# A change to a kernel

A Trainium2 kernel in raw Bass for eight cores. Each change is traced through the code before it is run; then its result is given, and at the end why.

## The inputs

From the reference program:

~~~python
D_MODEL = 1024
BATCH = 1
SEQ = 1024
DEPTH = 1
CTX_LEN = 256
GRID_W = 64
MLA_HEADS = 16
QK_NOPE = 64
QK_ROPE = 32
V_DIM = 64
Q_LORA = 256
KV_LORA = 128
ROPE_PAIRS = QK_ROPE // 4
ROPE_BASE = 10000.0
Q_BLOCK = 128
ATTN_SCALE = (QK_NOPE + QK_ROPE) ** -0.5
D_INNER = 2 * D_MODEL
SSM_HEAD_DIM = 64
SSM_HEADS = D_INNER // SSM_HEAD_DIM
SSM_GROUPS = 8
D_STATE = 128
D_CONV = 5
CHUNK = 128
CONV_DIM = D_INNER + 2 * SSM_GROUPS * D_STATE
D_FF = 4 * D_MODEL
N_MOD = 6
EPS = 1e-6
IN_SPLITS = (Q_LORA, KV_LORA, QK_ROPE, D_INNER, CONV_DIM, 2 * SSM_HEADS, D_MODEL, D_MODEL)
D_IN_PROJ = Q_LORA + KV_LORA + QK_ROPE + D_INNER + CONV_DIM + 2 * SSM_HEADS + 2 * D_MODEL
kernel_name = "hybrid_mla_ssd_dit_block"
~~~

The reference program's inputs, by name, type and shape, before any split over the cores:

~~~text
x: float32 [1, 1024, 1024]
c: float32 [1, 1024]
ctx: float32 [1, 256, 1024]
c_ctx: float32 [1024]
norm1_g: float32 [1, 1024]
norm2_g: float32 [1, 1024]
w_mod: float32 [1, 1024, 6144]
b_mod: float32 [1, 6144]
w_in: float32 [1, 1024, 8672]
q_a_g: float32 [1, 256]
w_uq: float32 [1, 256, 1536]
kv_a_g: float32 [1, 128]
w_ukv: float32 [1, 128, 2048]
qk_q_g: float32 [1, 96]
qk_k_g: float32 [1, 96]
conv_w: float32 [1, 5, 4096]
conv_b: float32 [1, 4096]
dt_bias: float32 [1, 2, 32]
a_log: float32 [1, 2, 32]
d_skip: float32 [1, 2, 32]
ssm_norm_g: float32 [1, 2048]
w_proj_a: float32 [1, 1024, 1024]
w_proj_b: float32 [1, 2048, 1024]
w_out: float32 [1, 1024, 1024]
w_mlp1: float32 [1, 1024, 4096]
w_mlp2: float32 [1, 4096, 1024]
~~~

## The kernel

This version passes the check below. Parts that the changes do not touch are left out, as marked.

~~~python
from contextlib import ExitStack
import numpy as np
import concourse.bass as bass
from concourse import mybir
F32 = mybir.dt.float32
F32R = mybir.dt.float32r
ALU = mybir.AluOpType
ACT = mybir.ActivationFunctionType
AX_X = mybir.AxisListType.X
CORES = 8
P = 128
D = 1024
KD = D // P
NLAT, NCTX = 1024, 256
NTOK = NLAT + NCTX
LT, CT = NLAT // P, NCTX // P
NT = LT + CT
OWN = CT
# ... lines 19 to 24 stand in the diff
QL, KVL = 256, 128
DI = 2 * D
SH, GROUPS, DS = 32, 8, 128
R = SH // GROUPS
HP = DI // SH
GC = DI // GROUPS
TAPS = 5
PAD = TAPS // 2
# ... lines 33 to 40 left out
COL_C = COL_B + GROUPS * DS
COL_DT = COL_C + GROUPS * DS
COL_GA = COL_DT + 2 * SH
# ... lines 44 to 47 left out
K_IDENT, K_MASKS, K_EDGE, K_SCAN = 0, P, 5 * P, 5 * P + 2 * NT * PAD
K_ALL = K_SCAN + NT * 2
def bcast(ap, *shape):
    return ap.to_broadcast([ap.shape[0], *shape])
class Chain:
    def __init__(self, eng, sem):
        self.eng, self.sem, self.n = eng, sem, 0
# ... lines 55 to 65 left out
    def sem(self, name):
        return self.nc.alloc_semaphore(name=name)
def root(pool, step, out, squares, width, minus_half):
    step(pool.tensor_scalar(squares, squares, 1.0 / width, EPS, ALU.mult, ALU.add))
    return pool.tensor_tensor(out, squares, minus_half[:, 0:out.shape[-1]], ALU.pow)
def split(eng, lo, raw, hi):
    return eng.tensor_tensor(lo, raw, hi, ALU.subtract)
# ... lines 73 to 76 left out
RANGES = tuple((t, t + 2) for t in range(0, NT, 2))
# ... lines 78 to 81 left out
def norm_in(k, block, keep, hH, hL, hown, load_more, raw, raw_in):
# ... lines 83 to 85 left out
    with ExitStack() as st:
        sb = lambda n, s, dt=F32: k.sb(st, n, s, dt)
        sem = lambda n: k.sem("n_" + n)
# ... lines 89 to 100 left out
        ps = k.banks(st, "ps_norm")
# ... lines 102 to 131 left out
        def _(pe):
# ... lines 133 to 151 left out
            def turn_rows(b):
                pe.wait_ge(row_ok, b + 1)
                if b == 0:
                    pe.wait_ge(sel_ok, 1)
                for c in range(4):
                    j = 4 * b + c
                    ins = pe.matmul(ps[:, 2, 2 * j:2 * j + 2], mrow[:, b % 2, c * P:(c + 1) * P], sel[:], start=True, stop=True)
                ins.then_inc(mod_turned, 1)
# ... lines 160 to 186 left out
        def _(dve):
# ... lines 188 to 190 left out
            dve.tensor_reduce(sel[:], ident.rearrange("p (j s) -> p s j", j=P // QUAD)[:, 0:2], AX_X, ALU.add).then_inc(sel_ok, 1)
# ... lines 192 to 209 left out
            dve.tensor_tensor(s, s, bcast(n1[:].unsqueeze(2), KD, 2), ALU.mult).then_inc(mod_ok, 1)
# ... lines 211 to 245 left out
        def rounded(act, r):
# ... lines 247 to 250 left out
            if r == own:
                act.activation(hown[:, :, PAD:PAD + P], h[:, :, OWN % 2 * P:(OWN % 2 + 1) * P], ACT.Copy).then_inc(own_ok, 1)
            if r == after:
                c0 = (OWN + 1) % 2 * P
                act.activation(hown[:, :, PAD + P:], h[:, :, c0:c0 + PAD], ACT.Copy).then_inc(own_ok, 1)
            if r == before:
                act.activation(hown[:, :, 0:PAD], h[:, :, 2 * P - PAD:], ACT.Copy).then_inc(own_ok, 1)
            act.activation(hH[:, :, columns(r)], h, ACT.Copy).then_inc(hi_ok, 1)
# ... lines 259 to 276 left out
XW_RING = 4
# ... lines 278 to 281 left out
SEG_ALL = TURN_ALL = (0, 1, 2)
# ... lines 283 to 298 left out
def ssd_params(k, st):
    sb = lambda n, s: k.sb(st, n, s)
    return ([sb(n, [P, 2 * SH]) for n in ("bias", "nega")]
            + [sb("skip2", [P, 2, SH]), sb("conv", [P, GROUPS, 4, TAPS + 1]), sb("gains", [P, GROUPS, 2]), sb("gT", [P, 3]), sb("gr", [P, ROPE])])
# ... lines 303 to 309 left out
def ssd(k, block, norm, params, par_in, keep, hH, hL, hown, cqT, ckvT, kr, uT, raw, raw_in, wH, wL):
    nc, io, last = k.nc, k.io, Handed()
# ... lines 312 to 316 left out
    scan = const[:, K_SCAN:K_ALL]
    N = NT * 2 * SH
    with ExitStack() as st:
        sb = lambda n, s, dt=F32: k.sb(st, n, s, dt)
        sem = lambda n: k.sem("s_" + n)
        xw = sb("xw", [P, XW_RING, 2 * GC])
        tk = sb("tk", [P, NT, GC + DS])
        wc = sb("wc", [P, KD, P])
        ones = sb("ones", [P, P])
        skip = sb("skip", [P, SH])
        W = sb("W", [P, NT, 2, SH])
        DT, EA = (sb(n, [P, 2, SH]) for n in ("DT", "EA"))
        DA = [sb(n, [P, 2, SH], F32R) for n in ("DAH", "DAL")]
# ... lines 330 to 334 left out
        H = sb("H", [P, 2 * GC])
        EC = sb("EC", [P, R * P])
        both = sb("both", [P, 2, R * P])
        sr = [sb(n, [P, 2, R * P], F32R) for n in ("srH", "srL")]
        cbm = ones
        xo = sb("xo_s", [P, GC])
        t1 = sb("t1", [P, 2, GC])
        xd = sb("xd", [P, GC])
        zs = sb("zs", [P, 2, GC])
        u = sb("u", [P, GC])
        ss = sb("ss_s", [P, 3, 2 * NT + 1])
        ssu = sb("ss_u", [P, 3])
        ps = k.banks(st, "ps_ssd")
        v, m, e, l, u_t, dA = (tk[:].rearrange("p t n -> p (t n)")[:, j * N:(j + 1) * N] for j in range(6))
        cs = xw[:].rearrange("p s n -> p (s n)")[:, 0:NT * KV_W].rearrange("p (t n) -> p t n", t=NT)
        cq = xw[:].rearrange("p s n -> p (s n)")[:, NT * KV_W:NT * KV_W + QL]
# ... lines 351 to 353 left out
        junk = t1[:, 0]
        wc_in, rope_in, hi_ok, lo_ok, first_used = sem("wc_in"), sem("rope_in"), sem("hi_ok"), sem("lo_ok"), sem("first_used")
        ring_mm, ring_ev, dt_ev = sem("ring_mm"), sem("ring_ev"), sem("dt_ev")
        turn_mm, turn_ev = sem("turn_mm"), sem("turn_ev")
# ... lines 358 to 364 stand in the diff
        chain_v, chain_a, chain_p = sem("chain_v"), sem("chain_a"), sem("chain_p")
        h = (hH, hL)
        w = (wH, wL)
        def piece(i, k_rows):
            return [t[:, i % FRONT_SPLIT].rearrange("p (k n) -> p k n", k=k_rows) for t in w]
        def wait_piece_used(eng, i):
            if i == 0:
                eng.wait_ge(first_used, 1)
            elif i < SMALL_ITEMS:
                eng.wait_ge(ring_mm, NT)
            elif i < SMALL_ITEMS + CQ_ITEMS:
# ... lines 376 to 379 left out
                    eng.wait_ge(ring_mm, job_of(g, j, len(SEGS) - 1) + 1)
                else:
                    eng.wait_ge(z_mm, g + 1)
        def per_head(ap, n=R):
# ... lines 384 to 389 stand in the diff
        def _(sp):
            def load(i):
                sp.wait_ge(lo_ok, i - FRONT_RAW + 1)
                sp.dma_start(raw[:, i % FRONT_RAW], io["w_front"][i]).then_inc(raw_in[i % FRONT_RAW], 16)
            for i in range(FRONT_RAW, SMALL_ITEMS + CQ_ITEMS):
                load(i)
            for g in range(GROUPS):
# ... lines 397 to 406 left out
        def _(pe):
# ... lines 408 to 425 left out
            def small():
                last = len(RANGES) - 1
                for r, (t0, t1) in enumerate(RANGES):
# ... lines 429 to 431 left out
                    for t in (t0, t1 - 1):
                        ring(t)
                        if r < last or t == t0:
                            for a, b in SMALL_PARTS[:2]:
                                small_part(t, a, b)
                        if t == t0 and r < last:
                            norm.turn_pair(r + 1)
                    norm.wait_split(pe, r)
                    if r < last:
# ... lines 441 to 459 left out
            def stream(g, ct, segs=SEG_ALL):
                i = item_of(g, ("xs0", "xs1", "B")[ct])
                pe.wait_ge(lo_ok, i + 1)
                wp = piece(i, KD)
                for seg in segs:
                    tok, width = SEGS[seg]
                    o = ring(job_of(g, ct, seg))
                    for kk in range(KD):
                        for a, b in PARTS:
                            ins = pe.matmul(o[:, 0:width], wp[a][:, kk], h[b][:, kk, tok:tok + width],
                                            start=kk == 0 and (a, b) == PARTS[0], stop=kk == KD - 1 and (a, b) == PARTS[-1])
                    ins.then_inc(ring_mm, 1)
# ... lines 472 to 477 left out
            def z_own(g):
                if g >= 1:
                    pe.wait_ge(z_ev, g)
                    pe.wait_ge(cbm_ok, g)
                for half, what in enumerate(("z0", "z1")):
# ... lines 483 to 485 left out
                    for kk in range(KD // 2):
                        k_all = half * KD // 2 + kk
                        for a, b in PARTS:
                            ins = pe.matmul(ps[:, 3, 0:GC], h[a][:, k_all, OWN * P:(OWN + 1) * P], wp[b][:, kk],
# ... lines 490 to 500 left out
            def decays():
# ... lines 502 to 504 left out
                for d, (end, own) in enumerate(((SLOW, UP), (SUP, LOW))):
                    pe.matmul(ps[:, 6 + d, 0:NT * SH], masks[:, end], three(dA)[:, :, d], start=True, stop=False)
                    pe.matmul(ps[:, 6 + d, 0:NT * SH], ones[:], three(u_t)[:, :, d], start=False, stop=True)
                    pe.matmul(ps[:, 6 + d, NT * SH:(NT + 1) * SH], masks[:, own], three(dA)[:, OWN, d], start=True, stop=True).then_inc(dec_mm, 1)
            def turn_rows(g, ct, cuts=TURN_ALL):
                what = ("xs0", "xs1", "B")[ct]
                pe.wait_ge(xb_ok, 4 * g + ct + 1)
                row = cv[:, (3 * g + ct) % 2]
                for j in cuts:
                    t0, t1_ = TURN_CUTS[j]
                    o = turn_bank(what, g, j)
                    for t in range(t0, t1_):
                        ins = pe.transpose(o[:, (t - t0) * P:(t - t0 + 1) * P], row[:, t * P:(t + 1) * P], ident)
                    ins.then_inc(turn_mm, 1)
            def state(g, begin=0, end=len(STATE_TILES)):
                if g >= 1 and begin == 0:
                    pe.wait_ge(t1_ok, g)
                for n in range(begin, end):
                    t = STATE_TILES[n]
                    if n == 0 or t in (TURN_CUTS[1][0], TURN_CUTS[2][0]):
# ... lines 525 to 546 stand in the diff
                ins.then_inc(yo_mm, 1)
            def own_y(g):
                pe.wait_ge(ec_ok, g + 1)
                pe.wait_ge(xo_ok, g + 1)
                for r in range(R):
                    ins = pe.matmul(ps[:, 7, r * P:(r + 1) * P], EC[:, r * P:(r + 1) * P], xo[:, r // 2 * P:(r // 2 + 1) * P], start=True, stop=True)
                ins.then_inc(y_mm, 1)
            def turn_u(g):
# ... lines 555 to 561 left out
            for g in range(GROUPS):
                stream(g, 0, (0, 1))
                if g >= 2:
                    turn_u(g - 2)
                if g >= 1:
                    turn_rows(g - 1, 2, (0, 1))
                stream(g, 0, (2,))
                if g >= 1:
                    turn_rows(g - 1, 2, (2,))
                    state(g - 1, 0, STATE_FIRST)
                stream(g, 1, (0,))
                if g >= 1:
                    state(g - 1, STATE_FIRST)
                stream(g, 1, (1, 2))
                if g == 0:
# ... lines 577 to 586 stand in the diff
                    z_own(g)
                c_own(g)
                if g >= 1:
                    own_y(g - 1)
                turn_rows(g, 1, (0, 1))
# ... lines 592 to 598 stand in the diff
            def hi(i):
                act.wait_ge(raw_in[i % FRONT_RAW], 16 * (i // FRONT_RAW + 1))
                if i >= FRONT_SPLIT:
                    wait_piece_used(act, i - FRONT_SPLIT)
                act.activation(wH[:, i % FRONT_SPLIT], raw[:, i % FRONT_RAW], ACT.Copy).then_inc(hi_ok, 1)
            def rows_in(g, ct, segs=SEG_ALL):
                for seg in segs:
# ... lines 606 to 610 left out
                    act.activation(pre[:, tok // P:(tok + width) // P, PAD:PAD + P],
                                   ps[:, n % 3, 0:width].rearrange("p (t n) -> p t n", n=P), ACT.Copy).then_inc(ring_ev, 1)
            def c_in(g):
                n = job_of(g, 3)
                act.wait_ge(ring_mm, n + 1)
                if g >= 1:
# ... lines 617 to 626 stand in the diff
                act.activation(row, row, ACT.Silu).then_inc(xb_ok, 1)
            def turned(*job):
                n = TURN[job]
                act.wait_ge(turn_mm, n + 1)
                return ps[:, 4 + n % 2]
            def rows_turned(g, ct, cuts=TURN_ALL):
                what = ("xs0", "xs1", "B")[ct]
                if g == 0 and ct == 0:
                    act.wait_ge(tab_ok, 1)
                if g >= 1 and ct == 0:
                    act.wait_ge(xd_ok, g)
                if g >= 1 and ct == 2:
                    act.wait_ge(st_mm, len(STATE_TILES) * g)
                for j in cuts:
                    t0, t1_ = TURN_CUTS[j]
                    o = turned(what, g, j)
                    act.activation(tk[:, t0:t1_, ct * P:(ct + 1) * P], o[:, 0:(t1_ - t0) * P].rearrange("p (t n) -> p t n", n=P),
                                   ACT.Copy).then_inc(turn_ev, 1)
# ... lines 645 to 650 left out
            def compressed_norm():
                step(act.activation(junk, cq, ACT.Square, accum_out=ss[:, 0, 2 * NT:]))
                for cols, width in ((slice(0, NT), KVL), (slice(NT, 2 * NT), ROPE), (slice(2 * NT, 2 * NT + 1), QL)):
                    step(act.activation(ss[:, 1, cols], ss[:, 0, cols], ACT.Ln, bias=eps[:], scale=1.0 / width))
                act.activation(ss[:, 2], ss[:, 1], ACT.Exp, scale=-0.5).then_inc(rs_c, 1)
            def compressed_out():
                for j in range(3):
                    o = turned("ckv", 0, j)
                    n_kv = min(4, NT - 4 * j)
                    ins = act.activation(ckvT[:, 4 * j * P:(4 * j + n_kv) * P], o[:, 0:n_kv * P], ACT.Copy, scale=gT[:, 2:3])
                    for c in range(4 - n_kv):
                        ins = act.activation(cqT[:, c], o[:, (n_kv + c) * P:(n_kv + c + 1) * P], ACT.Copy, scale=gT[:, c:c + 1])
                    ins.then_inc(turn_ev, 1)
            def tables():
                for d in range(2):
                    act.wait_ge(dec_mm, d + 1)
                    act.activation(W[:, :, d], ps[:, 6 + d, 0:NT * SH].rearrange("p (c h) -> p c h", c=NT), ACT.Exp)
                    act.activation(EA[:, d], ps[:, 6 + d, NT * SH:(NT + 1) * SH], ACT.Exp).then_inc(act_ok, 1)
            def own_decay(g):
                act.wait_ge(seg_mm, g + 1)
                if g >= 1:
                    act.wait_ge(y_mm, g)
                act.activation(EC[:], ps[:, 7], ACT.Exp).then_inc(e_ok, 1)
# ... lines 674 to 678 left out
            def u_out(g):
                o = turned("u", g, 0)
                for c in range(2):
                    ins = act.activation(uT[:, 2 * g + c], o[:, c * P:(c + 1) * P], ACT.Copy, scale=gains[:, g, c:c + 1])
                ins.then_inc(turn_ev, 1)
            def z_in(g):
# ... lines 685 to 687 left out
                act.activation(zs[:, g % 2], ps[:, 3, 0:GC], ACT.Silu).then_inc(z_ev, 1)
# ... lines 689 to 711 left out
            act.activation(cq, ps[:, JOB_CQ % 3, 0:QL], ACT.Copy).then_inc(ring_ev, 1)
# ... lines 713 to 719 left out
            for g in range(GROUPS):
# ... lines 721 to 734 left out
                    compressed_out()
                silu(g, 0)
                rows_in(g, 1)
# ... lines 738 to 748 stand in the diff
                    hi(item_of(g + 1, "xs0"))
                c_in(g)
                rows_turned(g, 1, (0, 1))
                z_in(g)
                rows_turned(g, 1, (2,))
                if g + 1 < GROUPS:
# ... lines 755 to 760 left out
            last.rows_turned, last.own_decay, last.own_norm, last.u_out, last.state_out = rows_turned, own_decay, own_norm, u_out, state_out
        @block.vector
        def _(dve):
            step = Chain(dve, chain_v)
            four = lambda a: a.rearrange("p (c d h) -> p c d h", c=NT, d=2)
            def small_out(t):
# ... lines 767 to 769 left out
                dve.tensor_tensor(v[:, t * 2 * SH:(t + 1) * 2 * SH], o[:, KV_W:KV_W + 2 * SH], bias[:], ALU.add).then_inc(dt_ev, 1)
            def tables_first():
# ... lines 772 to 779 left out
                dve.tensor_tensor(skip[:], skip2[:, 0], skip2[:, 1], ALU.add)
                dve.wait_ge(act_ok, 2)
                step(dve.tensor_scalar(u_t, e, 1.0, -1.0, ALU.add, ALU.add))
                step(dve.tensor_scalar(v, u_t, 0.0, None, ALU.is_equal))
                step(dve.tensor_tensor(u_t, u_t, v, ALU.add))
                step(dve.reciprocal(u_t, u_t))
                dve.wait_ge(act_ok, 3)
                step(dve.tensor_tensor(l, l, v, ALU.add))
                step(dve.tensor_tensor(l, l, e, ALU.mult))
                step(dve.tensor_tensor(l, l, u_t, ALU.mult))
                step(dve.tensor_tensor(m, l, m, ALU.add))
                step(dve.tensor_tensor(dA.rearrange("p (c h) -> p c h", c=NT), m.rearrange("p (c h) -> p c h", c=NT),
                                       bcast(nega[:].unsqueeze(1), NT, 2 * SH), ALU.mult))
                step(dve.tensor_tensor(per_head(e, 2 * NT), per_head(dA, 2 * NT), bcast(scan.unsqueeze(2), 2 * NT, SH), ALU.mult))
                step(dve.memset(u_t, 0.0))
                total, over = four(e), four(u_t)
                fwd = [t for t in reversed(STATE_TILES)]
                bwd = [t for t in STATE_TILES if t > OWN] + [0, 1]
                for n in range(1, len(STATE_TILES)):
                    for d, order in enumerate((fwd, bwd)):
                        ins = dve.tensor_tensor(over[:, order[n], d], over[:, order[n - 1], d], total[:, order[n - 1], d], ALU.add)
# ... lines 801 to 804 left out
            def compressed_scale():
                dve.wait_ge(rs_c, 1)
                dve.tensor_tensor(cs[:, :, 0:KVL], cs[:, :, 0:KVL], bcast(ss[:, 2, 0:NT].unsqueeze(2), NT, KVL), ALU.mult)
                dve.tensor_scalar(cq, cq, ss[:, 2, 2 * NT:], None, ALU.mult).then_inc(sc_ok, 1)
                step(dve.tensor_tensor(kr[:], cs[:, :, KVL:], bcast(ss[:, 2, NT:2 * NT].unsqueeze(2), NT, ROPE), ALU.mult))
                step(dve.tensor_tensor(kr[:], kr[:], bcast(gr[:].unsqueeze(1), NT, ROPE), ALU.mult))
# ... lines 811 to 813 left out
                for hf in range(2):
                    step(dve.tensor_tensor(halves(kb)[:, :, hf], halves(kr[:, CT:])[:, :, 1 - hf], halves(rope[:, 1])[:, :, hf], ALU.mult))
                step(dve.tensor_tensor(kr[:, CT:], ka, kb, ALU.add))
            def tables_last():
# ... lines 818 to 824 stand in the diff
                    if g >= 1:
                        dve.wait_ge(yo_mm, g)
                    out, tap_at = cvC[:], lambda j: preC[:, j:j + P]
                else:
# ... lines 829 to 835 left out
                cw = conv[:, g, ct]
                step(dve.tensor_scalar(out, tap_at(0), cw[:, 0:1], cw[:, TAPS:TAPS + 1], ALU.mult, ALU.add))
                for tap in range(1, TAPS):
                    ins = dve.scalar_tensor_tensor(out, tap_at(tap), cw[:, tap:tap + 1], out, ALU.mult, ALU.add)
# ... lines 840 to 845 stand in the diff
                    dve.wait_ge(ec_ok, g)
                dve.tensor_copy(cbm[:], ps[:, 3, GC:GC + P]).then_inc(cbm_ok, 1)
            def own_coefficients(g):
                dve.wait_ge(cbm_ok, g + 1)
                dve.wait_ge(e_ok, g + 1)
                dve.wait_ge(mix_ok, g + 1)
                step(dve.tensor_tensor(EC[:], EC[:], both[:, 0], ALU.mult))
                dve.tensor_tensor(per_head(EC[:]), per_head(EC[:]), bcast(cbm[:].unsqueeze(1), R, P), ALU.mult).then_inc(ec_ok, 1)
# ... lines 854 to 856 left out
                for d in range(2):
                    ins = dve.tensor_tensor(per_head(t1[:, d]), per_head(ps[:, 6, d * GC:(d + 1) * GC]),
                                            bcast(EA[:, d, g * R:(g + 1) * R].unsqueeze(2), R, HP), ALU.mult)
                ins.then_inc(t1_ok, 1)
            def own_gated(g):
# ... lines 862 to 866 left out
                dve.tensor_tensor(quads(u[:]), y_cols(ps[:, 7]), quads(xd[:]), ALU.add).then_inc(y_read, 1)
                dve.wait_ge(y_read, g + 1)
                dve.wait_ge(z_ev, g + 1)
                dve.tensor_tensor(u[:], u[:], zs[:, g % 2], ALU.mult).then_inc(u_ok, 1)
            def own_scaled(g):
# ... lines 872 to 887 left out
            dve.memset(pre[:, 0, 0:PAD], 0.0)
            dve.memset(pre[:, 1, PAD + P:], 0.0).then_inc(pads, 1)
            tables_first()
            compressed_scale()
# ... lines 892 to 897 stand in the diff
                convolve(g, 1)
                if g >= 1:
                    own_coefficients(g - 1)
                convolve(g, 2)
                if g >= 1:
                    own_gated(g - 1)
# ... lines 904 to 910 stand in the diff
            def lo(i):
                pool.wait_ge(hi_ok, i + 1)
                split(pool, wL[:, i % FRONT_SPLIT], raw[:, i % FRONT_RAW], wH[:, i % FRONT_SPLIT]).then_inc(lo_ok, 1)
            def halos(g, ct):
# ... lines 915 to 917 left out
                last, first, n = slice(P, P + PAD), slice(PAD, 2 * PAD), NT - 1
                pool.tensor_tensor(pre[:, CT + 1:, 0:PAD], pre[:, CT:n, last], edge[:, 0, CT + 1:], ALU.mult)
                pool.tensor_tensor(pre[:, CT, 0:PAD], pre[:, n, last], edge[:, 0, CT], ALU.mult)
                pool.tensor_tensor(pre[:, 1, 0:PAD], pre[:, 0, last], edge[:, 0, 1], ALU.mult)
# ... lines 922 to 928 left out
            def weighted(g):
                for j in range(3):
                    pool.wait_ge(turn_ev, TURN["xs1", g, j] + 1)
                pool.wait_ge(tab_ok, 1)
                for n, t in enumerate(STATE_TILES):
# ... lines 934 to 940 stand in the diff
                    ins.then_inc(xw_ok, 1)
            def own_x(g):
                if g >= 1:
                    pool.wait_ge(y_mm, g)
                own = per_head(tk[:, OWN, 0:GC])
                pool.tensor_copy(xo[:], tk[:, OWN, 0:GC]).then_inc(xo_ok, 1)
                if g >= 1:
                    pool.wait_ge(y_read, g)
                pool.tensor_tensor(per_head(xd[:]), own, bcast(skip[:, g * R:(g + 1) * R].unsqueeze(2), R, HP), ALU.mult).then_inc(xd_ok, 1)
            def mixed(g):
                if g >= 1:
                    pool.wait_ge(ec_ok, g)
                for d in range(2):
                    ins = pool.tensor_tensor(per_head(both[:, d]), bcast(DT[:, d, g * R:(g + 1) * R].unsqueeze(2), R, P),
                                             bcast(masks[:, (UP, LOW)[d]].unsqueeze(1), R, P), ALU.mult)
                step(ins)
                pool.tensor_tensor(both[:, 0], both[:, 0], both[:, 1], ALU.add).then_inc(mix_ok, 1)
            def masked(g):
                if g >= 1:
                    pool.wait_ge(seg_mm, g)
                for part in range(2):
                    for d in range(2):
                        ins = pool.tensor_tensor(per_head(sr[part][:, d]), bcast(DA[part][:, d, g * R:(g + 1) * R].unsqueeze(2), R, P),
                                                 bcast(masks[:, (UP, LOW)[d]].unsqueeze(1), R, P), ALU.mult)
                ins.then_inc(sr_ok, 1)
            def own_sum(g):
                pool.wait_ge(t1_ok, g + 1)
                pool.wait_ge(xd_ok, g + 1)
                step(pool.tensor_tensor(xd[:], xd[:], t1[:, 0], ALU.add))
                pool.tensor_tensor(xd[:], xd[:], t1[:, 1], ALU.add).then_inc(s2_ok, 1)
            def own_root(g):
                pool.wait_ge(usq_ok, g + 1)
                root(pool, step, ssu[:, 1:2], ssu[:, 0:1], GC, keep["minus_half"]).then_inc(rs_ok, 1)
            lo(0)
            lo(1)
            for r in range(1, len(RANGES)):
                norm.root_pair(r)
            for i in range(SMALL_ITEMS, SMALL_ITEMS + CQ_ITEMS + 3):
                lo(i)
            for g in range(GROUPS):
# ... lines 981 to 986 left out
                lo(item_of(g, "z0"))
# ... lines 988 to 991 left out
                lo(item_of(g, "z1"))
# ... lines 993 to 1002 left out
        def wait_streams(eng):
            eng.wait_ge(z_mm, GROUPS)
        def wait_ring(eng):
            eng.wait_ge(ring_ev, job_of(GROUPS - 1, 3) + 1 - NT)
        def wait_over(eng):
            eng.wait_ge(turn_ev, TURN["u", GROUPS - 1, 0] + 1)
        def wait_own_x(eng):
            eng.wait_ge(xd_ok, GROUPS)
        last.wait_own_x = wait_own_x
        last.wait_streams, last.wait_ring, last.wait_over = wait_streams, wait_ring, wait_over
# ... lines 1013 to 1025 left out
def pair_jobs(p):
    ahead = [("proj", p + AHEAD, j) for j in range(NT // 2)] if p + AHEAD < PAIRS else [None] * (NT // 2)
    turns = [("turn", p + 1, h, j) for h in range(2) for j in range(3)] if p + 1 < PAIRS else [None] * 6
# ... lines 1029 to 1047 left out
def attention(k, block, mixer, keep, cqT, ckvT, kr, attT, modrows, tail_raw, tail_in):
# ... lines 1049 to 1051 left out
    with ExitStack() as st:
        sb = lambda n, s, dt=F32: k.sb(st, n, s, dt)
        sem = lambda n: k.sem("a_" + n)
# ... lines 1055 to 1074 left out
        ps = k.banks(st, "ps_a")
# ... lines 1076 to 1111 left out
        def _(sp):
            mixer.wait_streams(sp)
# ... lines 1114 to 1118 left out
            mixer.wait_over(sp)
# ... lines 1120 to 1129 left out
        def _(pe):
# ... lines 1131 to 1203 left out
            g = GROUPS - 1
            mixer.wait_ring(pe)
            q_proj(0)
            q_proj(1)
            mixer.own_decays(g)
            mixer.turn_rows(g, 2)
            mixer.state(g, 0, STATE_FIRST)
            q_proj(2)
            mixer.state(g, STATE_FIRST)
            mixer.turn_u(g - 1)
# ... lines 1214 to 1219 stand in the diff
            mixer.own_y(g)
            pe.wait_ge(q_ok, 1)
            for j in range(HEADS // 4):
# ... lines 1223 to 1226 left out
            mixer.turn_u(g)
            for j in range(NT // 2):
                if j == 3:
                    mixer.wait_over(pe)
# ... lines 1231 to 1253 left out
        def projected(eng, copy, p, j, sem_ev):
            o = taken(eng, "proj", p, j).rearrange("p (t n) -> p t n", t=2)
            tiles = slice(2 * j, 2 * j + 2)
# ... lines 1257 to 1263 left out
        def _(act):
            step = Chain(act, chain_a)
            g = GROUPS - 1
            mixer.wait_streams(act)
            def q_out(j):
                act.activation(qv[:, j * 512:(j + 1) * 512], taken(act, "q", j), ACT.Copy).then_inc(ev_a, 1)
            q_out(0)
            q_out(1)
            mixer.rows_turned(g, 2)
            mixer.own_decay(g)
            act.activation(ckv[0][:], ckvT[:], ACT.Copy).then_inc(hi_ok, 1)
            act.wait_ge(wkv_in, 16)
            act.activation(wkv[0][:].rearrange("p a n -> p (a n)"), wkv_raw, ACT.Copy).then_inc(hi_ok, 1)
# ... lines 1277 to 1299 left out
            def q_turned(j):
                o = taken(act, "qturn", j)
                act.activation(QT[0:QKD, 4 * j:4 * j + 4], o[0:QKD].rearrange("p (h n) -> p h n", h=4), ACT.Copy, scale=gT[0:QKD, 0:1]).then_inc(ev_a, 1)
            def key_turned(p, h, j):
                o = taken(act, "turn", p, h, j)
                t0, t1 = SCORE_CUTS[j]
                act.activation(KT[0:QKD, p % 2, h, t0 * P:t1 * P], o[0:QKD, 0:(t1 - t0) * P], ACT.Copy, scale=gT[0:QKD, 1:2]).then_inc(ev_a, 1)
# ... lines 1307 to 1313 left out
            def late_product(n, i):
# ... lines 1315 to 1318 left out
                act.activation(prod[:, i], late[:, x % LATE_RING, 0], ACT.Copy, scale=act_c[:, 2 * i, 0:1]).then_inc(prod_ok, 1)
# ... lines 1320 to 1365 left out
        def _(dve):
            step = Chain(dve, chain_v)
            g = GROUPS - 1
            mixer.wait_streams(dve)
# ... lines 1370 to 1377 left out
            def q_reduce():
# ... lines 1379 to 1381 left out
                dve.tensor_reduce(ssq[:, 0, HEADS:], rows2[:, :, NOPE:], AX_X, ALU.add).then_inc(qred_ok, 1)
            rows = qv.rearrange("p (h x) -> p h x", h=HEADS)
            rot = rows[:, :, NOPE:]
            def q_scale_rotated():
                dve.wait_ge(qrs_ok, 1)
                dve.wait_ge(par_in, 48)
                step(dve.tensor_tensor(rot, rot, bcast(ssq[:, 0, HEADS:].unsqueeze(2), HEADS, ROPE), ALU.mult))
                step(dve.tensor_tensor(rot, rot, bcast(gr[:].unsqueeze(1), HEADS, ROPE), ALU.mult))
            def q_scale():
                dve.tensor_tensor(qa, rot, bcast(rope[:, 0].unsqueeze(1), HEADS, ROPE), ALU.mult)
                halves = lambda a: a.rearrange("p h (x e y) -> p h x e y", x=2, e=2)
                table = rope[:, 1].rearrange("p (x e y) -> p x e y", x=2, e=2)
                for x in range(2):
                    for e in range(2):
                        ins = dve.tensor_tensor(halves(qb)[:, :, x, e], halves(rot)[:, :, x, 1 - e], bcast(table[:, x, e].unsqueeze(1), HEADS, ROPE // 4), ALU.mult)
                step(ins)
                dve.tensor_tensor(rows[:, :, 0:NOPE], rows[:, :, 0:NOPE], bcast(ssq[:, 0, 0:HEADS].unsqueeze(2), HEADS, NOPE), ALU.mult)
                dve.tensor_tensor(rot, qa, qb, ALU.add).then_inc(q_ok, 1)
                dve.wait_ge(q_ok, 1)
            def key_reduce(p):
# ... lines 1402 to 1404 left out
                dve.tensor_reduce(ssk[:, 0], sq[:].rearrange("p (n x) -> p n x", x=NOPE), AX_X, ALU.add).then_inc(red_ok, 1)
# ... lines 1406 to 1423 left out
            def late_product(n, i):
                x = LATE_ITEMS * n + i
                dve.wait_ge(prod_ok, x + 1)
                dve.scalar_tensor_tensor(prod[:, i], late[:, x % LATE_RING, 1], act_c[:, 2 * i + 1, 0:1], prod[:, i], ALU.mult, ALU.add).then_inc(both_ok, 1)
            def late_row(n):
# ... lines 1429 to 1431 left out
                dve.tensor_tensor(modrows[:, n], o, modrows[:, n], ALU.add).then_inc(ev_v, 1)
# ... lines 1433 to 1439 left out
                    if AEMPTY[AJOB[(name, *which)]][0] == "v":
                        mine[name](*which)
            q_reduce()
# ... lines 1443 to 1448 stand in the diff
            key_reduce(1)
            mixer.own_gated(g)
            dve.wait_ge(lo_v, 1)
            dve.memset(vst[:, :, :, 1].rearrange("p s t x -> p (s t) x"), 1.0).then_inc(one_ok, 1)
            mixer.own_scaled(g)
            mixer.wait_own_x(dve)
# ... lines 1455 to 1460 left out
            mixer.wait_over(dve)
# ... lines 1462 to 1490 left out
        def _(pool):
            g = GROUPS - 1
            step = Chain(pool, chain_p)
            mixer.masked(g)
            mixer.mixed(g)
            mixer.own_root(g - 1)
            mixer.weighted(g)
            mixer.own_x(g)
# ... lines 1499 to 1507 left out
            def key_scale(p):
# ... lines 1509 to 1511 left out
                pool.tensor_tensor(kst[:].rearrange("p t h x -> p (t h) x")[:, :, 0:NOPE], kn[:, p % KN_RING].rearrange("p t h x -> p (t h) x"),
                                   bcast(ssk[:, 1].unsqueeze(2), 2 * NT, NOPE), ALU.mult).then_inc(kst_ok, 1)
            def late_part(n):
                if n >= 1:
                    pool.wait_ge(job_mm, AJOB["late", n - 1] + 1)
                for i in range(1, LATE_ITEMS):
# ... lines 1518 to 1520 left out
                    pool.tensor_tensor(part, prod[:, 0] if i == 1 else part, prod[:, i], ALU.add).then_inc(part_ok, 1)
            pool.wait_ge(qred_ok, 1)
            mixer.wait_own_x(pool)
# ... lines 1524 to 1569 left out
def tail(k, block, mixer, att, keep, hown, uT, attT, modrows, raw_kept, raw_in):
# ... lines 1571 to 1573 left out
    with ExitStack() as st:
        sb = lambda n, s, dt=F32: k.sb(st, n, s, dt)
        sem = lambda n: k.sem("e_" + n)
# ... lines 1577 to 1591 left out
        ps = k.banks(st, "ps_e")
# ... lines 1593 to 1613 left out
        def _(sp):
# ... lines 1615 to 1622 left out
            for half in range(HALVES):
                cols = slice(half * 512, half * 512 + 512)
                sp.wait_ge(out_ok, half + 1)
                sp.dma_start(io["out"][:, cols], x1[:, cols]).then_inc(stored, 16)
# ... lines 1627 to 1706 left out
        def _(act):
            next_hi = 0
            def hi_to(upto):
                nonlocal next_hi
                while next_hi < min(upto, len(TAIL)):
# ... lines 1712 to 1715 left out
                    act.activation(w[:, n % TAIL_SPLIT, 0], raw(n), ACT.Copy).then_inc(hi_ok, 1)
# ... lines 1717 to 1719 left out
            def turned_hi(n, dst, bank):
                act.wait_ge(turned, n + 1)
                act.activation(dst, ps[:, bank].rearrange("p (j n) -> p j n", n=P), ACT.Copy).then_inc(thi, 1)
            def first_hi(x):
# ... lines 1724 to 1727 left out
                if x == 0:
                    att.wait_keys_used(act)
                    act.activation(ho[0][:], hown[:, :, PAD:PAD + P], ACT.Copy).then_inc(st_hi, 1)
# ... lines 1731 to 1736 left out
            mixer.wait_over(act)
            act.activation(at[0][:], attT[:], ACT.Copy).then_inc(st_hi, 1)
            for g, name in enumerate(("ga", "gb")):
                for half in range(HALVES):
# ... lines 1741 to 1743 left out
                    if (name, half) == ("ga", 1):
                        act.activation(uu[0][:], uT[:], ACT.Copy).then_inc(st_hi, 1)
# ... lines 1746 to 1773 left out
        def _(dve):
# ... lines 1775 to 1802 left out
            for half in range(HALVES):
# ... lines 1804 to 1806 left out
                cols = slice(half * 512, half * 512 + 512)
# ... lines 1808 to 1813 left out
            for half in range(HALVES):
                lo_before("wb", half, 7)
                done(dve, "wb", half, 7)
                cols = slice(half * 512, half * 512 + 512)
                step(dve.tensor_tensor(sig[:, 2 + half], ps[:, 6 + half], sig[:, 2 + half], ALU.mult))
                dve.tensor_tensor(mg[:, cols], mg[:, cols], sig[:, 2 + half], ALU.add).then_inc(mg_ok, 1)
# ... lines 1820 to 1824 left out
            for half in range(HALVES):
                lo_before("wo", 0, 3) if half == 0 else lo_to(TAIL["wo", 1, 3] + NORM_AHEAD)
                done(dve, "wo", half, 3)
                cols = slice(half * 512, half * 512 + 512)
                step(dve.tensor_tensor(x1[:, cols], ps[:, 2 + half], gate1[:, cols], ALU.mult))
                dve.tensor_tensor(x1[:, cols], x1[:, cols], xo[:, cols], ALU.add).then_inc(x1_ok, 1)
            for half in range(HALVES):
                cols = slice(half * 512, half * 512 + 512)
# ... lines 1833 to 1835 left out
            for half in range(HALVES):
                cols = slice(half * 512, half * 512 + 512)
                dve.scalar_tensor_tensor(mg[:, cols], mg[:, cols], ss[:, 2:3], shift2[:, cols], ALU.mult, ALU.add).then_inc(xn_ok, 1)
# ... lines 1839 to 1855 left out
            for half in range(HALVES):
                cols = slice(half * 512, half * 512 + 512)
                step(dve.tensor_tensor(mg[:, cols], ps[:, 4 + half], gate2[:, cols], ALU.mult))
                dve.tensor_tensor(x1[:, cols], x1[:, cols], mg[:, cols], ALU.add).then_inc(out_ok, 1)
# ... lines 1860 to 1865 left out
def build(nc, io):
    k = Ctx(nc, io)
    with ExitStack() as top:
# ... lines 1869 to 1875 left out
        with nc.Block() as block:
            with ExitStack() as st:
# ... lines 1878 to 1882 left out
                mixer = ssd(k, block, norm, params, params_in, keep, hH, hL, hown, cqT, ckvT, kr, uT, raw, raw_in, wH, wL)
# ... lines 1884 to 1891 left out
def _constants(core):
# ... lines 1893 to 1898 left out
    scan = np.zeros((NT, 2), np.float32)
# ... lines 1900 to 1904 left out
    flat = np.concatenate([edge.ravel(), scan.ravel()])
# ... lines 1906 to 1973 left out
def program(inputs, nc):
# ... lines 1975 to 1977 left out
    io = {n[3:]: nc.dram_tensor(n, a.shape, F32, kind="ExternalInput").ap() for n, a in maps[0].items()}
    io["out"] = nc.dram_tensor("out_0", (P, D), F32, kind="ExternalOutput").ap()
# ... lines 1980 to 1990 left out
~~~

## The check

Each version is built for the chip and then run in the instruction-level simulator with its race detector on. The run must end, and the outputs must be finite and agree with the reference within bounds. A version can fail by a data race, a semaphore race, a deadlock, NaN or inf, wrong values, a read of memory that it has not written, or a refusal by the build. The simulator fills memory that was never written with NaN and refuses most reads of bytes that still belong to an earlier tile. The race detector takes semaphore waits and drains, with what follows from them, as order. Queue order serves between TensorE's matmuls and transposes, except in the row-tile case below; on another engine it does not order a compute instruction's write after an earlier compute instruction's read, whatever the distance. It also counts as data races, when nothing orders them, two engines on one PSUM bank and 32-partition quadrant, reads included; two matmuls from different row tiles of one tiling mode into one bank and quadrant; and two Pool instructions in which different Q7 cores both read or both write the same 16 partitions, the cores being counted from each operand's start partition. A wait on an engine's compute instruction covers its earlier compute instructions. Most reads of SBUF or PSUM bytes last written under another tensor's name are refused, padding included.

## Change 1, to the kernel above

~~~diff
--- before.py
+++ after.py
@@ -19,6 +19,8 @@
 MIRRORED = CORES // 2
 BACK_ONLY = tuple(range(OWN + 1, OWN + 1 + CORES // 2))
 STATE_TILES = tuple(t for t in range(NT) if t != OWN)
+ONE_WAY = tuple(t for t in STATE_TILES if t > BACK_ONLY[-1])
+BOTH_WAYS = len(STATE_TILES) - len(ONE_WAY)
 HEADS, NOPE, ROPE, VD = 16, 64, 32, 64
 QKD = NOPE + ROPE
 PAIRS = HEADS // 2
@@ -358,7 +360,7 @@
         dve_ok, act_ok, dec_mm, tab_ok, rs_c, sc_ok, ones_ok = (
             sem(n) for n in ("dve_ok", "act_ok", "dec_mm", "tab_ok", "rs_c", "sc_ok", "ones_ok"))
         halo_ok, conv_ok, xb_ok = sem("halo_ok"), sem("conv_ok"), sem("xb_ok")
-        xw_ok, st_mm, xd_ok, xo_ok, mix_ok, sr_ok, h_ok = (sem(n) for n in ("xw_ok", "st_mm", "xd_ok", "xo_ok", "mix_ok", "sr_ok", "h_ok"))
+        xw_ok, st_mm, h_read, xd_ok, xo_ok, mix_ok, sr_ok, h_ok = (sem(n) for n in ("xw_ok", "st_mm", "h_read", "xd_ok", "xo_ok", "mix_ok", "sr_ok", "h_ok"))
         seg_mm, e_ok, cb_mm, cbm_ok, ec_ok = (sem(n) for n in ("seg_mm", "e_ok", "cb_mm", "cbm_ok", "ec_ok"))
         yo_mm, t1_ok, s2_ok, y_mm, y_read, u_ok = (sem(n) for n in ("yo_mm", "t1_ok", "s2_ok", "y_mm", "y_read", "u_ok"))
         usq_ok, rs_ok, un_ok, z_mm, z_ev, pads = sem("usq_ok"), sem("rs_ok"), sem("un_ok"), sem("z_mm"), sem("z_ev"), sem("pads")
@@ -384,6 +386,9 @@
             return ap.rearrange("p (r x) -> p r x", r=n)
         def y_cols(ap):
             return ap.rearrange("p (a q x) -> p a q x", a=R // 2, x=HP)[:, :, 0:4:3]
+        def one_way(t):
+            j = ONE_WAY.index(t)
+            return ps[:, 3, 0:GC] if j == 0 else ps[:, 7, (j - 1) * GC:j * GC]
         def group_heads(tab, g):
             return tab[:, :, g * R:(g + 1) * R]
         @block.sync
@@ -525,22 +530,35 @@
                         j = [a <= t < b for a, b in TURN_CUTS].index(True)
                         pe.wait_ge(turn_ev, TURN["B", g, j] + 1)
                     pe.wait_ge(xw_ok, len(STATE_TILES) * g + n + 1)
-                    lo = GC if t in BACK_ONLY else 0
-                    pe.matmul(ps[:, 6, lo:2 * GC], tk[:, t, GC:], xw[:, (len(STATE_TILES) * g + n) % XW_RING, lo:],
-                              start=n == 0, stop=n == len(STATE_TILES) - 1).then_inc(st_mm, 1)
+                    x = xw[:, (len(STATE_TILES) * g + n) % XW_RING]
+                    if t in ONE_WAY:
+                        if t == ONE_WAY[0]:
+                            pe.wait_ge(z_ev, g + 1)
+                        if t == ONE_WAY[1]:
+                            if g == GROUPS - 1:
+                                pe.wait_ge(e_ok, g + 1)
+                            elif g >= 1:
+                                pe.wait_ge(y_read, g)
+                        pe.matmul(one_way(t), tk[:, t, GC:], x[:, GC:], start=True, stop=True).then_inc(st_mm, 1)
+                    else:
+                        lo = GC if t in BACK_ONLY else 0
+                        pe.matmul(ps[:, 6, lo:2 * GC], tk[:, t, GC:], x[:, lo:], start=n == 0, stop=n == BOTH_WAYS - 1).then_inc(st_mm, 1)
             def own_decays(g):
                 pe.wait_ge(sr_ok, g + 1)
                 if g >= 1:
                     pe.wait_ge(y_read, g)
+                if g < GROUPS - 1:
+                    pe.wait_ge(h_ok, g + 1)
                 for part in range(2):
                     for d in range(2):
                         ins = pe.matmul(ps[:, 7], ends[:, d], sr[part][:, d], start=part == d == 0, stop=part == d == 1)
                 ins.then_inc(seg_mm, 1)
-            def own_states(g):
+            def own_products(g):
                 pe.wait_ge(xb_ok, 4 * g + 4)
                 if g >= 1:
                     pe.wait_ge(cbm_ok, g)
                 pe.matmul(ps[:, 3, GC:GC + P], cv[:, (3 * g + 2) % 2, OWN * P:(OWN + 1) * P], cvC[:], start=True, stop=True).then_inc(cb_mm, 1)
+            def own_states(g):
                 pe.wait_ge(h_ok, g + 1)
                 for d in range(2):
                     ins = pe.matmul(ps[:, 6, d * GC:(d + 1) * GC], cvC[:], H[:, d * GC:(d + 1) * GC], start=True, stop=True)
@@ -577,10 +595,12 @@
                     turn_compressed()
                     decays()
                 if g >= 1:
+                    own_products(g - 1)
+                turn_rows(g, 0, (0, 1))
+                stream(g, 2, (0,))
+                if g >= 1:
                     own_decays(g - 1)
                     own_states(g - 1)
-                turn_rows(g, 0, (0, 1))
-                stream(g, 2, (0,))
                 turn_rows(g, 0, (2,))
                 stream(g, 2, (1, 2))
                 if g == GROUPS - 1:
@@ -592,7 +612,7 @@
                 if g < GROUPS - 1:
                     z_own(g)
                 turn_rows(g, 1, (2,))
-            last.turn_rows, last.state, last.own_decays, last.own_states, last.own_y, last.turn_u = turn_rows, state, own_decays, own_states, own_y, turn_u
+            last.turn_rows, last.state, last.own_decays, last.own_products, last.own_states, last.own_y, last.turn_u = turn_rows, state, own_decays, own_products, own_states, own_y, turn_u
         @block.scalar
         def _(act):
             step = Chain(act, chain_a)
@@ -617,10 +637,10 @@
                     act.wait_ge(conv_ok, 4 * g)
                 act.activation(preC[:], ps[:, n % 3, 0:TPAD], ACT.Copy).then_inc(ring_ev, 1)
             def state_out(g):
-                act.wait_ge(st_mm, len(STATE_TILES) * (g + 1))
+                act.wait_ge(st_mm, len(STATE_TILES) * g + BOTH_WAYS)
                 if g >= 1:
                     act.wait_ge(yo_mm, g)
-                act.activation(H[:], ps[:, 6], ACT.Copy).then_inc(h_ok, 1)
+                act.activation(H[:], ps[:, 6], ACT.Copy).then_inc(h_read, 1)
             def silu(g, ct):
                 act.wait_ge(conv_ok, 4 * g + ct + 1)
                 row = cv[:, (3 * g + ct) % 2] if ct < 3 else cvC[:]
@@ -738,11 +758,11 @@
                 hi(item_of(g, "z1"))
                 if g == 0:
                     tables()
-                if g >= 1:
-                    own_decay(g - 1)
                 rows_turned(g, 0, (0, 1))
                 silu(g, 1)
                 rows_in(g, 2, (0,))
+                if g >= 1:
+                    own_decay(g - 1)
                 rows_turned(g, 0, (2,))
                 rows_in(g, 2, (1, 2))
                 if g + 1 < GROUPS:
@@ -818,7 +838,9 @@
                 dve.wait_ge(act_ok, 5)
                 flat = W[:].rearrange("p c d h -> p (c d h)")
                 step(dve.tensor_tensor(flat, flat, m, ALU.mult))
-                dve.tensor_tensor(per_head(flat, 2 * NT), per_head(flat, 2 * NT), bcast(scan.unsqueeze(2), 2 * NT, SH), ALU.mult).then_inc(tab_ok, 1)
+                step(dve.tensor_tensor(per_head(flat, 2 * NT), per_head(flat, 2 * NT), bcast(scan.unsqueeze(2), 2 * NT, SH), ALU.mult))
+                turns = slice(ONE_WAY[0], ONE_WAY[-1] + 1)
+                dve.tensor_tensor(W[:, turns, 1], W[:, turns, 1], W[:, turns, 0], ALU.add).then_inc(tab_ok, 1)
             def convolve(g, ct):
                 dve.wait_ge(halo_ok, 4 * g + ct + 1)
                 if ct == 3:
@@ -840,6 +862,16 @@
                     if tap < TAPS - 1:
                         step(ins)
                 ins.then_inc(conv_ok, 1)
+            def states_summed(g):
+                dve.wait_ge(st_mm, len(STATE_TILES) * (g + 1))
+                dve.wait_ge(h_read, g + 1)
+                for t in ONE_WAY:
+                    for d in range(2):
+                        cols = slice(d * GC, (d + 1) * GC)
+                        ins = dve.scalar_tensor_tensor(H[:, cols], one_way(t), scan[:, 2 * t + d:2 * t + d + 1], H[:, cols], ALU.mult, ALU.add)
+                    if t != ONE_WAY[-1]:
+                        step(ins)
+                ins.then_inc(h_ok, 1)
             def own_masked(g):
                 dve.wait_ge(cb_mm, g + 1)
                 if g >= 1:
@@ -892,6 +924,7 @@
             for g in range(GROUPS):
                 convolve(g, 0)
                 if g >= 1:
+                    states_summed(g - 1)
                     own_masked(g - 1)
                 else:
                     tables_last()
@@ -904,7 +937,7 @@
                 convolve(g, 3)
                 if g >= 1:
                     own_scaled(g - 1)
-            last.own_masked, last.own_coefficients, last.own_gated, last.own_scaled = own_masked, own_coefficients, own_gated, own_scaled
+            last.states_summed, last.own_masked, last.own_coefficients, last.own_gated, last.own_scaled = states_summed, own_masked, own_coefficients, own_gated, own_scaled
         @block.gpsimd
         def _(pool):
             step = Chain(pool, chain_p)
@@ -934,7 +967,7 @@
                     x = len(STATE_TILES) * g + n
                     if x >= XW_RING:
                         pool.wait_ge(st_mm, x - XW_RING + 1)
-                    d0 = 1 if t in BACK_ONLY else 0
+                    d0 = 1 if t in BACK_ONLY + ONE_WAY else 0
                     for d in range(d0, 2):
                         ins = pool.tensor_tensor(per_head(xw[:, x % XW_RING, d * GC:(d + 1) * GC]), per_head(tk[:, t, 0:GC]),
                                                  bcast(W[:, t, d, g * R:(g + 1) * R].unsqueeze(2), R, HP), ALU.mult)
@@ -1214,6 +1247,7 @@
             pe.wait_ge(lo_v, 1)
             for j in range(NT // 2):
                 proj(0, j)
+            mixer.own_products(g)
             mixer.own_states(g)
             for j in range(NT // 2):
                 proj(1, j)
@@ -1443,6 +1477,7 @@
             empty([("proj", 0, j) for j in range(NT // 2)])
             q_scale_rotated()
             key_reduce(0)
+            mixer.states_summed(g)
             mixer.own_masked(g)
             mixer.own_coefficients(g)
             q_scale()
~~~

### Trace

1. Hunks in order.
 - `ONE_WAY`, `BOTH_WAYS`: a new tile set and a count.
 - A new semaphore `h_read`.
 - `one_way(t)`: places products in PSUM bank 3 columns 0:256 and in bank 7.
 - `state`: one-way tiles leave bank 6 and gain waits on `z_ev`, `e_ok`, `y_read`.
 - `own_decays`: waits on `h_ok` for all but the last group.
 - `own_products`: split off `own_states`, writes bank 3 columns 256:384.
 - PE loop: `own_products` comes before, and the decays and states after, `turn_rows(g, 0, (0, 1))` and `stream(g, 2, (0,))`.
 - `last` exports for PE.
 - ACT `state_out`: waits for a smaller `st_mm` count and increments `h_read`.
 - ACT `own_decay` moves after `rows_in(g, 2, (0,))`.
 - `tables_last`: sums the two directions of `W` for one-way tiles.
 - DVE `states_summed`: new, reads banks 3 and 7, updates `H`, increments `h_ok`; it is called in the loop and exported.
 - Pool `weighted`: writes only the d=1 half for one-way tiles.
 - Attention: PE calls `own_products`, DVE calls `states_summed`.

2. Numbers. NT = 10 and OWN = 2. `BACK_ONLY` = (3,4,5,6) and `STATE_TILES` = 0,1,3,...,9, nine tiles. `ONE_WAY` = (7,8,9) and `BOTH_WAYS` = 6. The one-way tiles are the last three, so n = 5 (tile 6) has stop=True. Tile 7 goes to bank 3 columns 0:256, tile 8 to bank 7 columns 0:256, tile 9 to bank 7 columns 256:512. Each lies within one bank.

3. Is the xw slot filled for what is read? `weighted` writes d=1 for tiles 3..9; PE reads `x[:, GC:]` for 7..9 and lo = GC for 3..6. Tiles 0 and 1 write both halves. The written and read halves match.

4. Is the value right? `W` is multiplied by `scan` in both directions, then the d=1 slot receives the sum. `states_summed` multiplies each product by `scan[t,d]`, a [P,1] scalar. If exactly one direction is live per one-way tile, as the names imply, this recovers the old sum. The scan constants are left out. The `step` before the add orders the read after the write. Both scalar_tensor_tensor operations take one PSUM tensor and one SBUF tensor, and write SBUF. This is legal.

5. `H`: ACT copies bank 6 after st_mm >= 9g+6, when the six two-way tiles are complete, since matmuls complete in order. DVE waits h_read >= g+1, then accumulates; between tiles `step` orders both halves, as a wait covers earlier instructions. PE reads `H` after h_ok >= g+1. ACT's next overwrite waits on yo_mm, which follows that read. Closed.

6. Does tile 7's matmul overwrite z or the C product in bank 3? For group g it waits z_ev >= g+1, so ACT has read z. PE passed `z_own(g)` earlier, whose `pe.wait_ge(cbm_ok, g)` covers the DVE copy of product g-1. At g = 0 there is no earlier product. Closed on entry to the bank.

7. Bank 7 entry: for g from 1 to 6, tile 8 waits y_read >= g, so DVE has finished the bank 7 read in `own_gated(g-1)`. For g = 7, decays were already written to bank 7, and e_ok >= 8 means ACT has read them. At g = 0 bank 7 held the `decays()` tables, read by ACT in `tables()`; ACT's z_ev 1 comes later in its loop, and tile 7 waited for it. Bank 7 exit: for g < 7, `own_decays(g)` waits h_ok >= g+1, after the DVE reads. For g = 7, `own_y` waits ec_ok 8, later on DVE than `states_summed(7)`. Closed.

8. Is there a cycle? In iteration 1, PE finishes `state(0)`, runs `own_products(0)`, `stream(1,2,(0,))`, then waits h_ok 1. DVE needs `convolve(1,0)`, st_mm 9 and h_read 1. ACT evacuates `rows_in(1,2,(0,))` before waiting for seg_mm in `own_decay(0)`. The moved ACT call matches the moved PE call, so no printed cycle appears.

9. Bank 3 exit: what separates DVE's read of tile 7 from the next PE write to bank 3? The read is `one_way(7)` inside `states_summed(g)`, after st_mm >= 9(g+1) and h_read >= g+1. The next PE write is `own_products(g)` into columns 256:384 of the same bank, all quadrants. Its waits are `xb_ok, 4 * g + 4` and `cbm_ok, g`. With g = 0: xb_ok >= 4 and no cbm wait. Nothing there names h_ok; the h_ok wait is in `own_decays` and `own_states`, both later on PE.

10. Can an indirect path supply the order? After `state(0, STATE_FIRST)`, PE runs `stream(1, 1, (1, 2))` and then `own_products(0)`. The lo_ok value was already met at `stream(1, 1, (0,))`, before `state(0)` finished, so it cannot imply `states_summed(0)`. The three-bank ring needs evacuation of the jobs three earlier, `stream(1,0)` segments 1 and 2. ACT evacuates these before the halos and `convolve(1,0)`, and DVE runs `states_summed(0)` only after that convolution. xb_ok 4 is the SiLU of group 0's C row, older still. None covers the DVE read.

11. A middle trip, g = 3: `own_products(3)` waits xb_ok 16 and cbm_ok 3. cbm_ok 3 comes from `own_masked(2)`, before `states_summed(3)` on DVE. Again there is no order. For g = 7, PE waits cbm_ok 7 from `own_masked(6)`; DVE also runs `states_summed(7)` before `own_masked(7)`. The reverse order is not supplied either: DVE waits cb_mm only after its bank 3 reads.

12. Disjoint columns do not help: the Trainium skill's PSUM page makes a TensorE write and a VectorE read on one bank and quadrant a collision even at disjoint columns. Also, start=True clears status bits, not data, so the values themselves would survive; the fault is the unordered access.

13. Weighing: the arithmetic, the `H` chain, bank 7 and the waiting order hold on the printed lines. Bank 3 has an unordered pair, PE's `own_products(g)` write against DVE's `states_summed(g)` read, first at g = 0, present on every group. The expected first failure is a PSUM bank race reported by the race detector.

Verdict before the run: it fails with a data race (chance of passing: 7 in 100).

### Result

The version failed with a data race.

~~~text
PsumBankConflict: PSUM bank conflict (core 0): DVE READ(ps_ssd) and the earlier PE WRITE(ps_ssd) both use PSUM bank 3, partitions 0-31, and nothing orders them: the earlier instruction is PE instruction #842 and engine DVE is only synchronized with PE instructions through #793.
Prior Instruction I-1201 :  PE Matmult wait:S[s_xb_ok]>=4 out=[dt.float32@ps_ssd_set+1792:[[4096, 128], [1, 128]]] in=[dt.float32@cvC_set:[[128, 128], [1, 128]], dt.float32@cv_set+256:[[2560, 128], [1, 128]]] start_tensor_calc=True stop_tensor_calc=True tile_size=(128, 128) tile_position=(0, 0)  update:S[s_cb_mm]++1
Current Instruction I-4577 : DVE TensorScalarPtr wait:S[s_h_read]>=1 out=[dt.float32@H_set:[[512, 128], [1, 256]]] in=[dt.float32@ps_ssd_set+1536:[[4096, 128], [1, 256]], dt.float32@const_set+694:[[700, 128], [1, 1]], dt.float32@H_set:[[512, 128], [1, 256]]] op0=AluOpType.mult reverse0=False op1=AluOpType.add reverse1=False apply_transpose=False is_tensor_scalar_addr=False is_scalar_tensor_tensor=True is_tensor_tensor_scan=False negate_second_output=False 
~~~

## Trying a fix

Step 9 found this. PE #842, waiting `s_xb_ok`>=4, is the `own_products(0)` write to bank 3 at +1792. The DVE read at +1536 is tile 7 in `states_summed(0)`, which knows PE only through #793. Waiting `h_ok` in `own_products` covers the loop and attention.

~~~diff
--- before.py
+++ after.py
@@ -555,4 +555,5 @@
                 ins.then_inc(seg_mm, 1)
             def own_products(g):
+                pe.wait_ge(h_ok, g + 1)
                 pe.wait_ge(xb_ok, 4 * g + 4)
                 if g >= 1:
~~~

`h_ok` g+1 comes from the last addition in `states_summed(g)`, so it covers the earlier bank 3 read; `z_own` follows on PE. DVE needs `convolve(g + 1, 0)`, nine state products and `h_read`, none of which depends on `own_products(g)` in printed lines. The earlier wait could close a cycle through left-out Pool or ACT lines, and attention's bank plan is left out too. These are the remaining risks, both moderate to small. Chance of passing: 82 in 100.

The patched version passed the check.

The pass confirms that waiting for `h_ok` in `own_products` orders the bank 3 accesses and that this wait deadlocks neither the loop nor attention; the patched version was not run on a chip. The patch cures the fault. It gives up an overlap: PE now waits for the sums before `turn_rows(g, 0, (0, 1))` and `stream(g, 2, (0,))`, which the change had moved ahead of its `h_ok` waits. The later waits in `own_decays` and `own_states` are now redundant.

## Why change 1 failed

Deciding rule, from the check and the Trainium skill's PSUM page: two engines on one bank and quadrant need an order, even at disjoint columns.

Before the change bank 3 held no state products. Its C product was read by `own_masked` behind `cb_mm`, and PE's next writes there waited for `cbm_ok`, so both directions were ordered.

The result on the chip would be at risk if the accesses overlap: that page gives `PSUM_COLLISION`, status 1004 and mostly wrong data for the reader.

The trace in hindsight. The trace's verdict was right and step 9 decided it: it listed the waits of `own_products` and found no `h_ok`; step 11 added that DVE waits `cb_mm` only after its reads.

One statement is false. Step 12, "so the values themselves would survive": clearing the bits keeps the stored bytes, but the PSUM page measured colliding reads as mostly wrong data.

The result bears out step 10, which found no indirect path at g = 0 but leaned on the left-out ring and halo lines. The failing run stopped at g = 0, so it does not show groups 3 and 7 of step 11. Step 4 assumed left-out scan values; the patched version's pass supports them in the simulator.

To carry over. When a change parks new matmul results in free columns of a PSUM bank, check that the new matmul and its new reader are each ordered, one way or the other and directly or through other waits, against every access of another engine to that bank and quadrant, reads and disjoint columns included.
